# Re-timing of per-cycle tasks on the matrix, scalar and vector engines: compressed-attention stages, query/key splits and gate reads

A Trainium2 kernel in raw Bass, reviewed for correctness before it was run.

## The reference

~~~python
import math
import jax, jax.numpy as jnp
from jax import lax
import numpy as np
D_MODEL = 1024
BATCH = 1
SEQ = 512
DEPTH = 2
HEAD_DIM = 64
NSA_HEADS = 16
NSA_GROUPS = 2
NSA_HPG = NSA_HEADS // NSA_GROUPS
NSA_WIDTH = NSA_HEADS * HEAD_DIM
CMP_BLOCK = 32
CMP_STRIDE = 16
CMP_HIDDEN = 2 * HEAD_DIM
SEL_BLOCK = 64
SEL_TOPK = 8
WINDOW = 512
SEL_Q_BLOCK = 64
FOX_HEADS = 16
FOX_WIDTH = FOX_HEADS * HEAD_DIM
Q_BLOCK = 128
ROPE_THETA = 10000.0
RMS_EPS = 1e-6
NEG_INF = -1e30
FORCED_SCORE = 1e4
SPLITS = (
    NSA_WIDTH,
    3 * 2 * NSA_GROUPS * HEAD_DIM,
    3 * NSA_HEADS,
    NSA_WIDTH,
    FOX_WIDTH,
    FOX_WIDTH,
    FOX_WIDTH,
    FOX_HEADS,
    FOX_WIDTH,
    2 * D_MODEL,
)
IN_COLS = sum(SPLITS)
kernel_name = 'nsa_fox_gated_hybrid'
def rms_norm(x, g):
    xf = x.astype(jnp.float32)
    y = xf * lax.rsqrt(jnp.mean(xf * xf, axis=-1, keepdims=True) + RMS_EPS)
    return (y * g.astype(jnp.float32)).astype(x.dtype)
def rope_tables(T, dtype):
    inv = ROPE_THETA ** (-jnp.arange(0, HEAD_DIM, 2, dtype=jnp.float32) / HEAD_DIM)
    ang = jnp.arange(T, dtype=jnp.float32)[:, None] * inv[None, :]
    return jnp.cos(ang).astype(dtype), jnp.sin(ang).astype(dtype)
def rope(x, cos, sin):
    d2 = HEAD_DIM // 2
    shape = (1, x.shape[1]) + (1,) * (x.ndim - 3) + (d2,)
    c, s = cos.reshape(shape), sin.reshape(shape)
    x1, x2 = x[..., :d2], x[..., d2:]
    return jnp.concatenate([x1 * c - x2 * s, x2 * c + x1 * s], axis=-1)
def masked_softmax(s, mask):
    p = jax.nn.softmax(jnp.where(mask, s, NEG_INF), axis=-1)
    return jnp.where(mask, p, 0.0)
def compress(k, pe, w1, w2):
    T = k.shape[1]
    n_cmp = (T - CMP_BLOCK) // CMP_STRIDE + 1
    idx = np.arange(n_cmp)[:, None] * CMP_STRIDE + np.arange(CMP_BLOCK)[None, :]
    blk = k[:, idx] + pe[None, None, :, None, :]
    hid = jax.nn.silu(jnp.einsum('bnlgd,ldh->bngh', blk, w1.reshape(CMP_BLOCK, HEAD_DIM, CMP_HIDDEN)))
    return jnp.einsum('bngh,hd->bngd', hid, w2)
def nsa_mixer(q, kv, gate_logits, pe_k, w1_k, w2_k, pe_v, w1_v, w2_v, cos, sin):
    B, T = q.shape[0], q.shape[1]
    G, HPG, D = NSA_GROUPS, NSA_HPG, HEAD_DIM
    scale = D ** -0.5
    q = q.reshape(B, T, NSA_HEADS, D)
    kv = kv.reshape(B, T, 6, G, D)
    k_c, v_c, k_s, v_s, k_w, v_w = [kv[:, :, i] for i in range(6)]
    t = jnp.arange(T)
    k_cmp = compress(k_c, pe_k, w1_k, w2_k)
    v_cmp = compress(v_c, pe_v, w1_v, w2_v)
    n_cmp = k_cmp.shape[1]
    qg = q.reshape(B, T, G, HPG, D)
    s_cmp = jnp.einsum('btghd,bngd->bghtn', qg, k_cmp).astype(jnp.float32) * scale
    blk_end = jnp.arange(n_cmp) * CMP_STRIDE + CMP_BLOCK - 1
    cmp_mask = blk_end[None, :] <= t[:, None]
    p_cmp = masked_softmax(s_cmp, cmp_mask)
    o_cmp = jnp.einsum('bghtn,bngd->btghd', p_cmp.astype(v_cmp.dtype), v_cmp)
    n_sel = T // SEL_BLOCK
    ci = np.arange(n_cmp)[:, None] * CMP_STRIDE
    sj = np.arange(n_sel)[None, :] * SEL_BLOCK
    overlap = jnp.asarray(((ci < sj + SEL_BLOCK) & (ci + CMP_BLOCK > sj)).astype(np.float32))
    imp = jnp.einsum('bghtn,nj->bgtj', p_cmp, overlap)
    sel_ids = jnp.arange(n_sel)
    cur = t // SEL_BLOCK
    forced = (sel_ids[None, :] == 0) | (sel_ids[None, :] == cur[:, None]) | (sel_ids[None, :] == cur[:, None] - 1)
    valid = sel_ids[None, :] * SEL_BLOCK <= t[:, None]
    score = jnp.where(forced, FORCED_SCORE, jnp.where(valid, imp, -1.0))
    k_top = min(SEL_TOPK, n_sel)
    _, sel_idx = lax.top_k(score, k_top)
    qr = rope(q, cos, sin).reshape(B, T, G, HPG, D)
    kb = rope(k_s, cos, sin).reshape(B, n_sel, SEL_BLOCK, G, D).transpose(0, 3, 1, 2, 4)
    vb = v_s.reshape(B, n_sel, SEL_BLOCK, G, D).transpose(0, 3, 1, 2, 4)
    n_qs = T // SEL_Q_BLOCK
    q_chunks = jnp.moveaxis(qr.reshape(B, n_qs, SEL_Q_BLOCK, G, HPG, D), 1, 0)
    idx_chunks = jnp.moveaxis(sel_idx.reshape(B, G, n_qs, SEL_Q_BLOCK, k_top), 2, 0)
    t_chunks = t.reshape(n_qs, SEL_Q_BLOCK)
    bi = jnp.arange(B)[:, None, None, None]
    gi = jnp.arange(G)[None, :, None, None]
    def sel_step(args):
        qc, ic, tc = args
        kg = kb[bi, gi, ic]
        vg = vb[bi, gi, ic]
        s = jnp.einsum('bqghd,bgqnld->bghqnl', qc, kg).astype(jnp.float32) * scale
        tok = ic[..., None] * SEL_BLOCK + jnp.arange(SEL_BLOCK)
        mask = (tok <= tc[None, None, :, None, None])[:, :, None]
        p = masked_softmax(s.reshape(B, G, HPG, SEL_Q_BLOCK, k_top * SEL_BLOCK),
                           mask.reshape(B, G, 1, SEL_Q_BLOCK, k_top * SEL_BLOCK))
        p = p.reshape(B, G, HPG, SEL_Q_BLOCK, k_top, SEL_BLOCK)
        return jnp.einsum('bghqnl,bgqnld->bqghd', p.astype(vg.dtype), vg)
    o_slc = lax.map(sel_step, (q_chunks, idx_chunks, t_chunks))
    o_slc = jnp.moveaxis(o_slc, 0, 1).reshape(B, T, G, HPG, D)
    kwp = jnp.pad(rope(k_w, cos, sin), ((0, 0), (WINDOW, 0), (0, 0), (0, 0)))
    vwp = jnp.pad(v_w, ((0, 0), (WINDOW, 0), (0, 0), (0, 0)))
    n_qw = T // Q_BLOCK
    qw_chunks = jnp.moveaxis(qr.reshape(B, n_qw, Q_BLOCK, G, HPG, D), 1, 0)
    starts = jnp.arange(n_qw, dtype=jnp.int32) * Q_BLOCK
    def win_step(args):
        qc, s0 = args
        kc = lax.dynamic_slice_in_dim(kwp, s0, WINDOW + Q_BLOCK, axis=1)
        vc = lax.dynamic_slice_in_dim(vwp, s0, WINDOW + Q_BLOCK, axis=1)
        tq = s0 + jnp.arange(Q_BLOCK)
        sk = s0 - WINDOW + jnp.arange(WINDOW + Q_BLOCK)
        mask = (sk[None, :] <= tq[:, None]) & (sk[None, :] > tq[:, None] - WINDOW) & (sk[None, :] >= 0)
        s = jnp.einsum('bqghd,bkgd->bghqk', qc, kc).astype(jnp.float32) * scale
        p = masked_softmax(s, mask)
        return jnp.einsum('bghqk,bkgd->bqghd', p.astype(vc.dtype), vc)
    o_win = lax.map(win_step, (qw_chunks, starts))
    o_win = jnp.moveaxis(o_win, 0, 1).reshape(B, T, G, HPG, D)
    g = jax.nn.sigmoid(gate_logits).reshape(B, T, 3, G, HPG)[..., None]
    o = g[:, :, 0] * o_cmp + g[:, :, 1] * o_slc + g[:, :, 2] * o_win
    return o.reshape(B, T, NSA_WIDTH)
def fox_mixer(q, k, v, f_logits, b_f):
    B, T = q.shape[0], q.shape[1]
    H, D = FOX_HEADS, HEAD_DIM
    scale = D ** -0.5
    q = q.reshape(B, T, H, D)
    k = k.reshape(B, T, H, D)
    v = v.reshape(B, T, H, D)
    log_f = jax.nn.log_sigmoid(f_logits.astype(jnp.float32) + b_f.astype(jnp.float32))
    F = jnp.cumsum(log_f, axis=1).transpose(0, 2, 1)
    n_q = T // Q_BLOCK
    q_chunks = jnp.moveaxis(q.reshape(B, n_q, Q_BLOCK, H, D), 1, 0)
    F_chunks = jnp.moveaxis(F.reshape(B, H, n_q, Q_BLOCK), 2, 0)
    starts = jnp.arange(n_q, dtype=jnp.int32) * Q_BLOCK
    key_pos = jnp.arange(T)
    def fox_step(args):
        qc, Fq, s0 = args
        s = jnp.einsum('bqhd,bkhd->bhqk', qc, k).astype(jnp.float32) * scale
        s = s + Fq[..., None] - F[:, :, None, :]
        mask = key_pos[None, :] <= (s0 + jnp.arange(Q_BLOCK))[:, None]
        p = masked_softmax(s, mask)
        return jnp.einsum('bhqk,bkhd->bqhd', p.astype(v.dtype), v)
    o = lax.map(fox_step, (q_chunks, F_chunks, starts))
    return jnp.moveaxis(o, 0, 1).reshape(B, T, FOX_WIDTH)
def setup_inputs(seed: int = 0) -> dict:
    key = jax.random.key(seed)
    ks = jax.random.split(key, 14)
    f32 = jnp.float32
    def nrm(k, shape, scale):
        return jax.random.normal(k, shape, f32) * scale
    return {
        'x': nrm(ks[0], (BATCH, SEQ, D_MODEL), 1.0),
        'norm_g': 1.0 + nrm(ks[1], (DEPTH, D_MODEL), 0.01),
        'w_in': nrm(ks[2], (DEPTH, D_MODEL, IN_COLS), D_MODEL ** -0.5),
        'b_forget': jax.random.uniform(ks[3], (DEPTH, FOX_HEADS), f32, 1.0, 5.0),
        'cmp_pe_k': nrm(ks[4], (DEPTH, CMP_BLOCK, HEAD_DIM), 0.1),
        'cmp_w1_k': nrm(ks[5], (DEPTH, CMP_BLOCK * HEAD_DIM, CMP_HIDDEN), (CMP_BLOCK * HEAD_DIM) ** -0.5),
        'cmp_w2_k': nrm(ks[6], (DEPTH, CMP_HIDDEN, HEAD_DIM), CMP_HIDDEN ** -0.5),
        'cmp_pe_v': nrm(ks[7], (DEPTH, CMP_BLOCK, HEAD_DIM), 0.1),
        'cmp_w1_v': nrm(ks[8], (DEPTH, CMP_BLOCK * HEAD_DIM, CMP_HIDDEN), (CMP_BLOCK * HEAD_DIM) ** -0.5),
        'cmp_w2_v': nrm(ks[9], (DEPTH, CMP_HIDDEN, HEAD_DIM), CMP_HIDDEN ** -0.5),
        'w_proj_nsa': nrm(ks[10], (DEPTH, NSA_WIDTH, D_MODEL), NSA_WIDTH ** -0.5),
        'w_proj_fox': nrm(ks[11], (DEPTH, FOX_WIDTH, D_MODEL), FOX_WIDTH ** -0.5),
        'w_out': nrm(ks[12], (DEPTH, D_MODEL, D_MODEL), D_MODEL ** -0.5),
        'final_g': 1.0 + nrm(ks[13], (D_MODEL,), 0.01),
    }
def reference(x, norm_g, w_in, b_forget, cmp_pe_k, cmp_w1_k, cmp_w2_k, cmp_pe_v, cmp_w1_v, cmp_w2_v,
              w_proj_nsa, w_proj_fox, w_out, final_g):
    T = x.shape[1]
    cos, sin = rope_tables(T, x.dtype)
    split_at = np.cumsum(SPLITS)[:-1].tolist()
    for l in range(DEPTH):
        h = rms_norm(x, norm_g[l])
        proj = jnp.einsum('btd,dc->btc', h, w_in[l])
        q_a, kv_a, g_a, z_a, q_b, k_b, v_b, f_b, z_b, merge = jnp.split(proj, split_at, axis=-1)
        y_a = nsa_mixer(q_a, kv_a, g_a, cmp_pe_k[l], cmp_w1_k[l], cmp_w2_k[l],
                        cmp_pe_v[l], cmp_w1_v[l], cmp_w2_v[l], cos, sin) * jax.nn.silu(z_a)
        y_b = fox_mixer(q_b, k_b, v_b, f_b, b_forget[l]) * jax.nn.silu(z_b)
        r_a, r_b = jnp.split(merge, 2, axis=-1)
        merged = (jax.nn.sigmoid(r_a) * jnp.einsum('btc,cd->btd', y_a, w_proj_nsa[l])
                  + jax.nn.sigmoid(r_b) * jnp.einsum('btc,cd->btd', y_b, w_proj_fox[l]))
        x = x + jnp.einsum('btd,de->bte', merged, w_out[l])
    return rms_norm(x, final_g)
_drawn_inputs = setup_inputs
def setup_inputs(seed=0):
    import zlib
    import numpy as np
    out = dict(_drawn_inputs(seed))
    spreads = {}
    factors = {'norm_g': 8.0,
     'cmp_pe_k': 8.0,
     'cmp_w1_k': 2.826,
     'cmp_w2_k': 2.778,
     'cmp_pe_v': 4.951,
     'final_g': 5.485}
    for name, (base, spread) in spreads.items():
        noise = np.random.default_rng([zlib.crc32(name.encode()), seed]).standard_normal(out[name].shape)
        drawn = base * np.exp(spread * noise) if base else spread * noise
        out[name] = __import__('jax').numpy.asarray(drawn.astype(out[name].dtype))
    for name, factor in factors.items():
        out[name] = (out[name] * factor).astype(out[name].dtype)
    return out
~~~

## The kernel before

This version passed the check below.

Parts that the change does not touch are left out, as marked.

~~~python
from contextlib import ExitStack
import numpy as np
import concourse.bass as bass
from concourse import mybir
F32 = mybir.dt.float32
F32R = mybir.dt.float32r
ALU = mybir.AluOpType
ACT = mybir.ActivationFunctionType
AX_X = mybir.AxisListType.X
P = 128
T = 512
D = 1024
DEPTH = 2
HD = 64
HEADS = 16
PAIRS = HEADS // 2
GROUPS = 2
KT = D // P
QT = T // P
CMP_BLOCK, CMP_STRIDE = 32, 16
N_CMP = (T - CMP_BLOCK) // CMP_STRIDE + 1
N_PAD = 32
GF = 4 * HEADS
CJ = CMP_BLOCK // 2
NEG = -1.0e30
BIG = 3.0e38
SCALE = HD ** -0.5
EPS = 1e-6
C_QA = 0
C_KV = C_QA + D
C_G = C_KV + 3 * 2 * GROUPS * HD
C_ZA = C_G + 3 * HEADS
C_QB = C_ZA + D
C_KB = C_QB + D
C_VB = C_KB + D
C_F = C_VB + D
C_ZB = C_F + HEADS
C_RA = C_ZB + D
C_RB = C_RA + D
IN_COLS = C_RB + D
KV_UNITS = [(C_KV, P), (C_KV + P, P), (C_G, 3 * HEADS), (C_F, HEADS),
            (C_KV + 2 * P, P), (C_QA, P), (C_KV + 4 * P, P), (C_KV + 3 * P, P), (C_KV + 5 * P, P), (C_ZA, P)]
U_VALUES, U_CYCLE, U_MERGE, U_OUT, U_ALL = 9, 18, 56, 88, 96
V_CHUNKS = 4
CYCLE_UNITS = 5
CYCLE_STEPS = 24
S_ALL = CYCLE_STEPS * PAIRS
A_ALL = 6 * PAIRS
SM_RING = 5
CB_PARTS = 10
C_PLACE = 2 * CJ * P + 2 * HD + GROUPS * T + 2 * CJ * GROUPS * N_PAD + 4 * GROUPS * N_PAD
GAINS, PLACES = (DEPTH + 1) * KT, 2 * DEPTH * CJ
LAG_SCALE, LAG_PV = 1, 5
KEY_SLOT = 12
PT_COLS = 3 * 384 + T
def spread(total, busy):
    level = 0.0
    while sum(max(0.0, level - b) for b in busy) < total:
        level += 0.05
    cum, done = [], 0.0
    for b in busy:
        done += max(0.0, level - b)
        cum.append(min(total, int(done)))
    cum[-1] = total
# ... lines 65 to 71 left out
def narrow_lags(s):
    return () if s % 2 else (8, 7)
NSA_ORDER = [(0, 1), (0, 0), (1, 0), (0, 2), (0, 3), (1, 1), (1, 2), (1, 3)]
SCORE_COST = {(0, 0): 1.0, (1, 0): 0.0}
class Plan:
    def __init__(self, last=False):
        self.last = last
        self.slots = CYCLE_STEPS + (LAG_PV if last else 0)
        busy = [0.0] * self.slots
        for s in range(self.slots):
            for lags, cost in (((-1,), self.score_cost), (turn_lags(s), self.turn_cost),
                               (value_lags(s), self.value_cost)):
                for lag in lags:
                    if not last or s - lag < CYCLE_STEPS:
                        busy[s] += cost((s - lag) % CYCLE_STEPS)
        for s, cost in ((1, 2.0), (5, 2.0), (11, 1.0), (19, 1.0)):
            busy[s] += cost
        if last:
            busy = [b + 0.8 if KEY_SLOT <= s < CYCLE_STEPS else b for s, b in enumerate(busy)]
        self.cum = spread(24 * CYCLE_UNITS, busy)
        self.begin, self.end = {}, []
        for u in range(CYCLE_UNITS):
            first = next(s for s in range(self.slots) if self.cum[s] > 24 * u)
            self.begin.setdefault(first, []).append(u)
            self.end.append(next(s for s in range(self.slots) if self.cum[s] >= 24 * u + 24))
    @staticmethod
    def score_cost(n):
        if n < 2 * len(NSA_ORDER) and NSA_ORDER[n % 8][1] == 0:
            return SCORE_COST[NSA_ORDER[n % 8]]
        return (1.0, 1.0, 1.5, 2.0)[NSA_ORDER[n % 8][1] if n < 16 else n % QT]
    @staticmethod
# ... lines 103 to 107 left out
class Cycle:
    def __init__(self, l, i, g, first=False, last=False, next_g=None):
        self.l, self.i, self.g, self.first, self.last = l, i, g, first, last
        self.next_g = g if next_g is None else next_g
        self.plan = Plan(last)
        self.first_unit = l * U_ALL + U_CYCLE + CYCLE_UNITS * i
        self.nsa, self.fox = Pair(True, l, i, g), Pair(False, l, i, g)
    def unit(self, u):
        return divmod(self.first_unit + u, 2)
    def step(self, s):
        if s < 0:
            return None if self.first else (Pair(False, self.l, self.i - 1, self.g), 8 + s)
        if s < 16:
            return self.nsa, s
        if s < CYCLE_STEPS:
            return self.fox, s - 16
        return None if self.last else (Pair(True, self.l, self.i + 1, self.next_g), s - CYCLE_STEPS)
class Pair:
    def __init__(self, nsa, l, i, group):
        self.nsa, self.l, self.i, self.g = nsa, l, i, group
        self.steps = 16 if nsa else 8
        self.b = 0 if nsa else 1
        self.s0 = l * S_ALL + CYCLE_STEPS * i + (0 if nsa else 16)
        self.a0 = l * A_ALL + 6 * i + (0 if nsa else 4)
        self.r = l * (2 * PAIRS) + 2 * i + (0 if nsa else 1)
# ... lines 133 to 153 left out
def bass_trunk(nc, x, norm_g, w_in, b_forget, pe_k, w1_k, w2_k, pe_v, w1_v, w2_v, w_nsa, w_fox,
               w_out, final_g, rope_c, rope_s, out):
    ctx = ExitStack()
    with ctx:
        scope = [ctx]
        def sb(name, shape, dt=F32):
            return scope[-1].enter_context(nc.sbuf_tensor(name, shape, dt))
        def psum(name, shape):
            return ctx.enter_context(nc.psum_tensor(name, shape, F32))
        def sem(name):
            return ctx.enter_context(nc.semaphore(name))
# ... lines 165 to 282 left out
        x_dram = nc.dram_tensor("x_scratch", [P, KT, T], F32, kind="Internal").ap()
        f_dram = nc.dram_tensor("f_scratch", [HEADS, 2, T], F32R, kind="Internal").ap()
# ... lines 285 to 308 left out
        X_DVE, X_ACT = KT // 2, KT // 2
# ... lines 310 to 399 left out
        LATE, HALF = P * (KT - 2), D // 2
# ... lines 401 to 410 left out
        N_CONSTS = 12
        F_ROWS, F_OWN = slice(GF // 2, GF), slice(3 * HEADS, GF)
# ... lines 413 to 547 left out
        def _(pool):
# ... lines 549 to 575 left out
            def rotate(l, n, src, to=q_rope):
# ... lines 577 to 579 left out
                if n == 2:
                    pool.wait_ge(part_lo_done, l * 26 + 1)
                    apart(pool)
                pool.tensor_tensor(to[:, :], src[:, :], cosT[:, :], ALU.mult).then_inc(rope_parts, 1)
# ... lines 584 to 634 left out
            def body(cycle):
                plan, l, i = cycle.plan, cycle.l, cycle.i
                todo = {}
                def at(slot, what):
                    todo.setdefault(slot, []).append(what)
                at(0, lambda: bias_of(cycle.fox))
# ... lines 641 to 647 left out
                else:
                    at(plan.end[2] + 4, lambda: q_sin(l * 10 + 3 + i))
                    at(plan.end[2] + 5, lambda: q_sum(l * 10 + 3 + i))
                for s in range(max([plan.slots] + [k + 1 for k in todo])):
                    if s < plan.slots and s - LAG_SCALE < CYCLE_STEPS and cycle.step(s - LAG_SCALE):
                        scale_step(*cycle.step(s - LAG_SCALE))
                    for what in todo.get(s, []):
                        what()
            for l in range(DEPTH):
                if l == 0:
# ... lines 658 to 691 left out
        def _(act):
# ... lines 693 to 712 left out
            def swap_copy(c, places=range(4), c_prev=True, src=q_raw):
# ... lines 714 to 720 left out
                if 3 in places:
                    ins.then_inc(swap_done, 1)
            def q_round(heads, waits, src=q_rope):
                for s, value in waits:
                    act.wait_ge(s, value)
                for h in heads:
                    ins = act.activation(q_nsa[own(h), h, :], src[own(h), :], ACT.Copy)
                if 1 in heads:
                    ins.then_inc(part_hi_done, 1)
            def qf_round(waits):
# ... lines 731 to 735 left out
                ins.then_inc(part_hi_done, 1)
            def kf_round(waits, heads=(0, 1)):
                for s, value in waits:
                    act.wait_ge(s, value)
                for h in heads:
                    for rows in (own(h), other(h)):
                        ins = act.activation(kf_hi[rows, h, :], qk_raw[own(h), :], ACT.Copy)
                        if h == 0 and rows == other(0):
                            ins.then_inc(kf_first, 1)
                if 1 in heads:
                    ins.then_inc(part_hi_done, 1)
            def k_round(src, places, waits):
# ... lines 748 to 753 left out
            def v_round(n, to):
                act.wait_ge(v_turned, n + 1)
                act.activation(to, misc[:, :].rearrange("p (k s d) -> p s k d", k=QT, s=2),
                               ACT.Copy).then_inc(v_hi_done, 1)
            def z_tanh_of(r, b):
                act.wait_ge(z_raw_done, r + 2)
                act.wait_ge(z_done, r + 1)
# ... lines 761 to 765 left out
            def body(cycle):
                plan, l, i, nsa, fox = cycle.plan, cycle.l, cycle.i, cycle.nsa, cycle.fox
                todo = {}
                def at(slot, what):
                    todo.setdefault(slot, []).append(what)
                for slot, units in plan.begin.items():
                    for u in units:
                        at(slot, lambda u=u: split_hi(*cycle.unit(u + 1)))
                qk = 2 * (l * PAIRS + i)
                at(plan.end[0] + 2, lambda: qf_round([(qk_raw_done, qk + 1), (s_mm, nsa.s0 + 1)]))
                key = plan.end[1] + (1 if cycle.first else 0)
                at(key + 2, lambda: kf_round([(qk_raw_done, qk + 2)], (0,)))
                at(key + 4, lambda: kf_round([], (1,)))
                c = l * 10 + 3 + i
                if not cycle.last:
                    for lag, what in ((2, lambda: swap_copy(c, (0, 1))),
                                      (3, lambda: swap_copy(c, (2, 3))),
                                      (6, lambda: q_round((0,), [(rope_done, c + 1), (s_mm, fox.s0 + 1)])),
                                      (7, lambda: q_round((1,), []))):
                        at(plan.end[2] + lag, what)
                z = 2 if cycle.last else 3
                at(plan.end[z] + 4, lambda: z_tanh_of(fox.r, 1))
                if not cycle.first:
                    at(max(0, Plan().end[4] + 1 - CYCLE_STEPS) + 2, lambda: z_tanh_of(nsa.r, 0))
                def exp_step(pair, s):
                    t = pair.s0 + s
                    ring, width = t % SM_RING, P * (pair.at(s)[1] + 1)
                    act.wait_ge(s_max, t + 1)
                    act.activation(prob_of(ring)[:, 0:width], prob_of(ring)[:, 0:width], ACT.Exp,
                                   bias=row_max[:, ring:ring + 1], scale=-1.0,
                                   accum_out=row_sum[:, ring:ring + 1]).then_inc(s_exp, 1)
                def hi_step(pair, s):
                    a, qt = pair.at(s)
                    act.wait_ge(s_turned, pair.s0 + s + 1)
                    if pair.starts(s) and not (cycle.first and pair.nsa and a < 2):
                        act.wait_ge(pv_mm, pair.a0 + a - 1)
                    act.activation(pt_tiles(pt_hi, a, qt), turned_tiles(s, qt), ACT.Copy)\
                        .then_inc(pt_hi_done, 1)
                def lower_half(pair, h):
                    act.wait_ge(pv_mm, pair.a0 + pair.steps // QT // 2 * (h + 1))
                    act.activation(o_low[:, h, :], o_pair[HD:2 * HD, :], ACT.Copy, scale=0.5).then_inc(o_low_done, 1)
                if not cycle.first:
                    before = Pair(False, l, i - 1, cycle.g)
                    at(2, lambda: lower_half(before, 0))
                    at(6, lambda: lower_half(before, 1))
                at(14, lambda: lower_half(nsa, 0))
                at(22, lambda: lower_half(nsa, 1))
                if cycle.last:
                    at(CYCLE_STEPS + 2, lambda: lower_half(fox, 0))
                    at(CYCLE_STEPS + 6, lambda: lower_half(fox, 1))
                    at(plan.end[3] + 3, lambda: gate_tanh(l, 0, 0))
                if cycle.first:
                    at(2, lambda: z_tanh_of(2 * PAIRS * l, 0))
                m = nsa.m
                def cmp_exponent():
                    act.wait_ge(cmp_pool, 3 * m + 1)
                    act.activation(pc[:, :, :], pc[:, :, :], ACT.Exp, scale=SCALE).then_inc(cmp_exp, 1)
                def cmp_copy():
                    act.wait_ge(cmp_turned, m + 1)
                    for odd in range(2):
                        ins = act.activation(every_other(own(0), odd), turned_pc(odd), ACT.Copy)
                    ins.then_inc(cmp_pt_hi, 1)
                at(3, cmp_exponent)
                at(7, cmp_copy)
                for s in range(max([plan.slots] + [k + 1 for k in todo])):
                    if s < CYCLE_STEPS:
                        exp_step(*cycle.step(s))
                    for lag in turn_lags(s):
                        if s < plan.slots and s - lag < CYCLE_STEPS and cycle.step(s - lag):
                            hi_step(*cycle.step(s - lag))
                    for what in todo.get(s, []):
                        what()
            act.dma_start(gain_rows[0:KT * DEPTH, :], norm_g.rearrange("l (k p) -> (l k) p", p=P)).then_inc(gains_landed, 16)
            act.dma_start(gain_rows[KT * DEPTH:GAINS, :], final_g.rearrange("(k p) -> k p", p=P)).then_inc(gains_landed, 16)
            for a, pe in ((0, pe_k), (1, pe_v)):
                first = P - PLACES + a * DEPTH * CJ
                act.dma_start(gain_rows[first:first + DEPTH * CJ, :], pe.rearrange("l (j a) d -> (l j) (a d)", a=2)
                              ).then_inc(places_landed, 16)
            act.wait_ge(consts, 2)
# ... lines 845 to 1058 left out
        def _(dve):
            def split_lo(half, par, width=P):
                dve.wait_ge(w_hi_done, 2 * half + par + 1)
                dve.tensor_tensor(w_lo[:, par, :, 0:width], w_raw[:, par, :, 0:width],
# ... lines 1063 to 1098 left out
            def v_of(half, par, to, waits):
# ... lines 1100 to 1102 left out
                scaled(to, acc[par][:, :]).then_inc(v_raw_done, 1)
            def z_raw_of(half, par, r, b):
                dve.wait_ge(unit_mm, 2 * half + par + 1)
                dve.wait_ge(y_mul, r + 1)
                scaled(z_silu[:, b, :], acc[par][:, :]).then_inc(z_raw_done, 1)
            def gate_of(half, l, e, par):
                dve.wait_ge(unit_mm, 2 * half + par + 1)
                scaled(m_th[:, e % 2, par, :], acc[par][:, :]).then_inc(m_raw_done, 1)
            def q_cos(c):
                dve.wait_ge(raw_done, c + 1)
                dve.tensor_tensor(q_rope[:, :], q_raw[:, :], cosT[:, :], ALU.mult).then_inc(rope_parts, 1)
            def q_rest(parts, src=q_rope):
                dve.wait_ge(part_hi_done, parts + 1)
                for h in range(2):
                    ins = dve.tensor_tensor(q_nsa[other(h), h, :], src[own(h), :], q_nsa[own(h), h, :],
                                            ALU.subtract)
                ins.then_inc(part_lo_done, 1)
            def qf_rest(parts):
                dve.wait_ge(part_hi_done, parts + 1)
                for h in range(2):
                    ins = dve.tensor_tensor(q_fox[other(h), h, 0, :], qk_raw[own(h), :], q_fox[own(h), h, 0, :],
                                            ALU.subtract)
                ins.then_inc(part_lo_done, 1)
            def kf_rest(parts, heads=(0, 1), m=None):
                if 1 in heads:
                    dve.wait_ge(part_hi_done, parts + 1)
                else:
                    dve.wait_ge(kf_first, m + 1)
                for h in heads:
                    ins = dve.tensor_tensor(kf_lo[own(h), h, :], qk_raw[own(h), :], kf_hi[own(h), h, :],
                                            ALU.subtract)
                if 1 in heads:
                    ins.then_inc(part_lo_done, 1)
                else:
                    ins.then_inc(kf_first_lo, 1)
            def k_rest(src, places, parts):
                dve.wait_ge(part_hi_done, parts + 1)
                for h, (b, stream) in enumerate(places):
                    for rows in (own(h), other(h)):
                        ins = dve.tensor_tensor(kk_lo[rows, b, stream, :], src[own(h), :],
                                                kk_hi[own(h), b, stream, :], ALU.subtract)
                ins.then_inc(part_lo_done, 1)
            def v_rest(n, to, hi):
                dve.wait_ge(v_hi_done, n + 1)
                dve.tensor_tensor(to, misc[:, :].rearrange("p (k s d) -> p s k d", k=QT, s=2), hi,
                                  ALU.subtract).then_inc(v_lo_done, 1)
            def z_silu_of(r, b):
                dve.wait_ge(z_th_done, r + 1)
                dve.scalar_tensor_tensor(z_silu[:, b, :], z_th[:, :], 1.0, z_silu[:, b, :],
                                         ALU.add, ALU.mult).then_inc(z_done, 1)
            def body(cycle):
                plan, l, i, nsa, fox = cycle.plan, cycle.l, cycle.i, cycle.nsa, cycle.fox
                todo = {}
                def at(slot, what):
                    todo.setdefault(slot, []).append(what)
                parts = l * 26 + 3 + 3 * i
                qk = 2 * (l * PAIRS + i)
                z = 2 if cycle.last else 3
                for slot, units in plan.begin.items():
                    for u in units:
                        at(slot + 1, lambda u=u: split_lo(*cycle.unit(u + 1)))
                def qk_of(n):
                    half, par = cycle.unit(n)
                    dve.wait_ge(unit_mm, 2 * half + par + 1)
                    if n == 1 or not cycle.first:
                        dve.wait_ge(part_lo_done, parts + 1 if n == 1 else parts - 1)
                    scaled(qk_raw[:, :], acc[par][:, :]).then_inc(qk_raw_done, 1)
                at(plan.end[0] + 1, lambda: qk_of(0))
                at(plan.end[0] + 3, lambda: qf_rest(parts))
                key = plan.end[1] + (1 if cycle.first else 0)
                at(key + 1, lambda: qk_of(1))
                at(key + 3, lambda: kf_rest(parts + 1, (0,), nsa.m))
                at(key + 5, lambda: kf_rest(parts + 1, (1,)))
                if not cycle.last:
                    c = l * 10 + 3 + i
                    at(plan.end[2] + 1, lambda: raw_of(*cycle.unit(2), c, [(rope_done, c), (cmp_s, nsa.m + 1)]))
                    at(plan.end[2] + 4, lambda: q_cos(l * 10 + 3 + i))
                    at(plan.end[2] + 8, lambda: q_rest(parts + 2))
                at(plan.end[z] + 2, lambda: z_raw_of(*cycle.unit(z), fox.r, 1))
                at(plan.end[z] + 5, lambda: z_silu_of(fox.r, 1))
                if not cycle.first:
                    late = max(0, Plan().end[4] + 1 - CYCLE_STEPS)
                    at(late, lambda: z_raw_of(*cycle.unit(-1), nsa.r, 0))
                    at(late + 3, lambda: z_silu_of(nsa.r, 0))
                if cycle.last:
                    at(plan.end[3] + 1, lambda: gate_of(*cycle.unit(3)[:1], l, 0, 0))
                def max_step(pair, s):
                    t, qt, ring = pair.s0 + s, pair.at(s)[1], (pair.s0 + s) % SM_RING
                    width = P * (qt + 1)
                    bank, first = pair.score_place(s)
                    dve.wait_ge(s_mm, t + 1)
                    if not (cycle.first and pair.nsa and s < SM_RING):
                        dve.wait_ge(s_turned, t - SM_RING + 1)
                    apart(dve)
                    dve.tensor_tensor_reduce(prob_of(ring)[:, 0:width], scores[bank][:, first:first + width],
                                             causal[:, T - width:T], -SCALE, BIG, ALU.add, ALU.min,
                                             row_max[:, ring:ring + 1]).then_inc(s_max, 1)
                def invert_step(pair, s):
                    dve.wait_ge(s_exp, pair.s0 + s + 1)
                    ring = (pair.s0 + s) % SM_RING
                    dve.reciprocal(row_inv[:, ring:ring + 1], row_sum[:, ring:ring + 1]).then_inc(s_inv, 1)
                def lo_step(pair, s):
                    a, qt = pair.at(s)
                    dve.wait_ge(pt_hi_done, pair.s0 + s + 1)
                    dve.tensor_tensor(pt_tiles(pt_lo, a, qt), turned_tiles(s, qt), pt_tiles(pt_hi, a, qt),
                                      ALU.subtract).then_inc(pt_lo_done, 1)
                def head_output(pair, h):
                    dve.wait_ge(o_low_done, 2 * pair.r + h + 1)
                    y = y_all[0 if pair.nsa else 1][own(h), bass.ds(pair.i, 1), :]
                    dve.scalar_tensor_tensor(y, o_pair[0:HD, :].unsqueeze(1), 0.5, o_low[:, h:h + 1, :],
                                             ALU.mult, ALU.add).then_inc(o_read, 1)
                if not cycle.first:
                    before = Pair(False, l, i - 1, cycle.g)
                    at(3, lambda: head_output(before, 0))
                    at(7, lambda: head_output(before, 1))
                at(16, lambda: head_output(nsa, 0))
                at(23, lambda: head_output(nsa, 1))
                if cycle.last:
                    at(CYCLE_STEPS + 3, lambda: head_output(fox, 0))
                    at(CYCLE_STEPS + 6, lambda: head_output(fox, 1))
                m = nsa.m
                def cmp_top():
                    dve.wait_ge(cmp_s, m + 1)
                    flat = misc[:, 0:2 * QT * N_PAD].rearrange("p (a n) -> p a n", n=N_PAD)
                    mask = cmp_mask[:, :, :, :].rearrange("p q h n -> p (q h) n")
                    dve.tensor_tensor(pc[:, :, :], flat, mask, ALU.add).then_inc(cmp_dve, 1)
                    dve.wait_ge(cmp_dve, 4 * m + 1)
                    dve.tensor_reduce(pc_max[:, :], pc[:, :, :], AX_X, ALU.max).then_inc(cmp_dve, 1)
                def cmp_norm():
                    dve.wait_ge(cmp_exp, m + 1)
                    dve.tensor_reduce(pc_sum[:, :], pc[:, :, :], AX_X, ALU.add).then_inc(cmp_dve, 1)
                    dve.wait_ge(cmp_dve, 4 * m + 3)
                    dve.reciprocal(pc_inv[:, :], pc_sum[:, :]).then_inc(cmp_dve, 1)
                def cmp_rest():
                    dve.wait_ge(cmp_pt_hi, m + 1)
                    for odd in range(2):
                        ins = dve.tensor_tensor(every_other(own(1), odd), turned_pc(odd), every_other(own(0), odd),
                                                ALU.subtract)
                    ins.then_inc(cmp_pt_lo, 1)
                at(2, cmp_top)
                at(4, cmp_norm)
                at(8, cmp_rest)
                if cycle.first:
                    at(3, lambda: z_silu_of(2 * PAIRS * l, 0))
                for s in range(max([plan.slots] + [k + 1 for k in todo])):
                    def step(lag):
                        now = s < plan.slots and s - lag < CYCLE_STEPS
                        return cycle.step(s - lag) if now else None
                    if step(LAG_SCALE):
                        invert_step(*step(LAG_SCALE))
                    if step(0):
                        max_step(*step(0))
                    for lag in low_lags(s):
                        if step(lag):
                            lo_step(*step(lag))
                    for what in todo.get(s, []):
                        what()
            dve.memset(row_inv[:, 0:1], 0.0).then_inc(w_lo_done, 2)
            dve.memset(row_inv[:, 1:2], 0.0).then_inc(z_done, 1)
# ... lines 1262 to 1271 left out
            u_low(0, 0, x_places[0][:, :])
            split_lo(0, 0)
            u_low(0, 1, x_places[1][:, :])
            u_low(0, 2, x_places[2][:, :])
            turned_x(0)
            for k in range(3, KT):
                u_low(0, k, x_places[k][:, :])
            split_lo(0, 1)
            for k in (4, 2, 6):
                turned_x(k)
# ... lines 1282 to 1294 left out
            for l in range(DEPTH):
# ... lines 1296 to 1298 left out
                if l:
                    split_lo(*kv(1))
                    gf_lower()
                variance(l)
# ... lines 1303 to 1318 left out
                def hidden(a):
                    dve.wait_ge(c_th_done, 2 * l + a + 1)
                    dve.scalar_tensor_tensor(c_hid[:, a, :], c_th[:, a, :], 1.0, turned[a][:, 0:GROUPS * N_PAD],
                                             ALU.add, ALU.mult).then_inc(c_hid_done, 1)
                split_lo(*kv(4))
                if l == 0:
                    dve.wait_ge(rstd_spread, 1)
# ... lines 1326 to 1328 left out
                c_raw_of(1)
                split_lo(*kv(5))
                dve.wait_ge(gf_low_done, l + 1)
                dve.tensor_tensor(gf[:, :], o_pair[0:GF, :], gf_low[:, :], ALU.add).then_inc(gf_sum_done, 1)
# ... lines 1333 to 1339 left out
                dve.scalar_tensor_tensor(f_b[F_ROWS, :], f_a[F_ROWS, :], -1.0, f_a[F_ROWS, :],
                                         ALU.mult, ALU.max).then_inc(f_step, 1)
                raw_of(*kv(4), l * 10, [(rope_done, l * 10)] if l else [], bank=scores[0][:, :])
                dve.wait_ge(pads, 2 + 5 * l + 1)
                blocks(0)
                split_lo(*kv(6))
                blocks(1)
                raw_of(*kv(5), l * 10 + 1, [(rope_done, l * 10 + 1)])
# ... lines 1348 to 1354 left out
                dve.tensor_scalar(f_b[F_ROWS, :], f_b[F_ROWS, :], -1.0 / SCALE, None, ALU.mult).then_inc(f_step, 1)
                split_lo(*kv(7))
                dve.wait_ge(g_turned, l + 1)
                dve.tensor_scalar(gates[:, :, :], misc[:, 0:QT * 3 * HEADS].rearrange("p (q c) -> p q c", q=QT),
# ... lines 1359 to 1368 left out
                hidden(1)
                split_lo(*kv(8))
                q_rest(l * 26 + 1, q_turn)
                dve.wait_ge(f_exp, 3 * l + 3)
                dve.tensor_tensor(f_lo[F_ROWS, :], f_b[F_ROWS, :], f_hi[F_ROWS, :], ALU.subtract).then_inc(f_step, 1)
                v_of(*kv(7), z_silu[:, 0, :], [])
                split_lo(*kv(9))
                v_of(*kv(8), z_silu[:, 1, :], [])
                dve.wait_ge(pads, 2)
# ... lines 1378 to 1544 left out
        def _(pe):
# ... lines 1546 to 1591 left out
            def body(cycle):
                plan, l, i, nsa, fox = cycle.plan, cycle.l, cycle.i, cycle.nsa, cycle.fox
                extra = {}
                def score_step(pair, s, parts=(0, 1)):
                    a, qt = pair.at(s)
                    h, stream, branch = pair.atts()[a]
# ... lines 1598 to 1601 left out
                    both = pair.nsa and qt == 0
                    if s == 0 and 0 in parts:
                        pe.wait_ge(part_lo_done, l * 26 + 3 * pair.i + (3 if pair.nsa else 4))
                        if not pair.nsa:
                            pe.wait_ge(kf_first_lo, pair.m + 1)
                            pe.wait_ge(f_landed, 32 * (pair.m + 1))
                    if s == QT and not pair.nsa and 0 in parts:
                        pe.wait_ge(part_lo_done, l * 26 + 3 * pair.i + 5)
                    if s == 0 and cycle.first and pair is nsa:
                        pe.wait_ge(vf_lo_done, 2 * QT * l + QT)
                    if 0 in parts and not (cycle.first and pair is nsa and s < 2):
                        pe.wait_ge(s_max, pair.s0 + s - (2 if pair.nsa and s % 8 == 3 else 1))
                    if both:
# ... lines 1615 to 1620 left out
                    q_with = q_nsa[:, h, cols] if pair.nsa else q_fox[:, h, 1, cols]
                    if 0 in parts:
                        pe.matmul(to, q_hi, k_hi, start=True, stop=False)
                    if 1 in parts:
                        pe.matmul(to, q_with, k_lo, start=False, stop=True).then_inc(s_mm, 2 if both else 1)
                def turn_step(pair, s, scored=None, ended=None):
                    qt = pair.at(s)[1]
                    if scored:
                        score_step(*scored, parts=(0,))
                    if ended:
                        value_narrow(*ended, 0)
# ... lines 1632 to 1636 left out
                    for kt in range(qt + 1):
# ... lines 1638 to 1641 left out
                        if kt == 0 and scored:
                            score_step(*scored, parts=(1,))
                        if kt == 0 and ended:
                            value_narrow(*ended, 1)
# ... lines 1646 to 1662 left out
                def value_narrow(pair, a, m):
# ... lines 1664 to 1668 left out
                    if m:
                        ins.then_inc(pv_mm, 1)
                def cmp_scores():
                    pe.wait_ge(raw_done, l * 10 + 3 + i)
                    pe.wait_ge(cb_ready, CB_PARTS * l + 2)
# ... lines 1674 to 1676 left out
                    for qt in range(QT):
                        ins = pe.matmul(misc[:, 64 * qt:64 * qt + 64], q_raw[:, P * qt:P * qt + P],
                                        kcb[:, nsa.g, :], start=True, stop=True)
                    ins.then_inc(cmp_s, 1)
                def cmp_turn():
                    pe.wait_ge(cmp_pool, 3 * nsa.m + 3)
                    apart(pe)
                    for j in range(QT // 2):
                        ins = pe.transpose(misc[:, P * j:P * j + P],
                                           pc[:, 4 * j:4 * j + 4, :].rearrange("p h n -> p (h n)"), ident[:, :])
                    ins.then_inc(cmp_turned, 1)
                def cmp_values(h):
                    if h == 0:
                        pe.wait_ge(cmp_pt_lo, nsa.m + 1)
                    pe.matmul(o_pair[:, :], vcb[:, nsa.g, h, :], pc_t[:, :], start=False, stop=False)
                for slot, what in ((1, cmp_scores), (5, cmp_turn), (11, lambda: cmp_values(0)),
                                   (19, lambda: cmp_values(1))):
                    extra.setdefault(slot, []).insert(0, what)
                def ending(s, lags):
                    for lag in lags:
                        now = cycle.step(s - lag) if s - lag < CYCLE_STEPS else None
                        if now and now[0].ends(now[1]):
                            return now[0], now[0].at(now[1])[0]
                    return None
                for s in range(plan.slots):
                    if ending(s, value_lags(s)):
                        extra.setdefault(s, []).append(lambda now=ending(s, value_lags(s)): value_step(*now))
                def ended_at(s):
                    return ending(s, narrow_lags(s))
                if cycle.first:
                    score_step(nsa, 0)
                done = 0
                for s in range(max([plan.slots] + [k + 1 for k in extra])):
                    scored = cycle.step(s + 1) if s < CYCLE_STEPS else None
                    narrow = scored and not scored[0].nsa and scored[0].starts(scored[1])
                    now = cycle.step(s) if s < CYCLE_STEPS else None
                    begun = now if now and not now[0].nsa and now[0].starts(now[1]) else None
                    turns = [cycle.step(s - lag) for lag in turn_lags(s) if s < plan.slots and s - lag < CYCLE_STEPS]
                    turns = [step for step in turns if step]
                    for n, step in enumerate(turns):
# ... lines 1717 to 1723 left out
                    while done < want:
                        u = done // 24
                        stop = min(want, 24 * u + 24)
                        unit_piece(done - 24 * u, stop - 24 * u, *cycle.unit(u), free=bank_read(cycle, u))
                        done = stop
                    for what in extra.get(s, []):
                        what()
                if cycle.last:
                    value_narrow(fox, 1, 0)
                    value_narrow(fox, 1, 1)
            def run_in(n):
                for _ in range(n):
# ... lines 1736 to 1776 left out
            for l in range(DEPTH):
# ... lines 1778 to 1840 left out
                def values(n):
# ... lines 1842 to 1844 left out
                    w_of = [w[:, par, :, :].rearrange("p (k j) c -> p k (j c)", k=2) for w in (w_hi, w_lo)]
                    pe.wait_ge(w_lo_done, unit + 3)
                    for t in range(QT):
                        bank, cols = values_banks(part)[t], slice(P * t, P * t + P)
# ... lines 1849 to 1942 left out
_INS = ["x", "norm_g", "w_in", "b_forget", "cmp_pe_k", "cmp_w1_k", "cmp_w2_k", "cmp_pe_v", "cmp_w1_v",
# ... lines 1944 to 1950 left out
def kernel(**inputs):
# ... lines 1952 to 1955 left out
    for name in _INS:
        a = np.ascontiguousarray(inputs[name])
        arrays[f"in_{name}_dram"] = a
        args.append(nc.dram_tensor(f"in_{name}_dram", a.shape, mybir.dt.from_np(a.dtype), kind="ExternalInput").ap())
    for name, a in zip(("rope_cos", "rope_sin"), rope_tables()):
        arrays[f"in_{name}_dram"] = a
        args.append(nc.dram_tensor(f"in_{name}_dram", a.shape, mybir.dt.from_np(a.dtype), kind="ExternalInput").ap())
    args.append(nc.dram_tensor("out_0_dram", (1, T, D), F32, kind="ExternalOutput").ap())
# ... lines 1964 to 1967 left out
~~~

## The change

The kernel runs each layer as eight cycles of 24 attention steps, with projection units and small tasks placed at numbered slots in the compute engines' instruction streams. This version moves the compressed-attention transpose, copies and value product to later slots. It splits the low-part computation of the fox query into one task per head and shifts the weight splits, the key low part and the z-gate reads by a slot or two. The aim is to spread the vector and scalar work so that fewer steps wait, with the semaphore protocol left as it was.

~~~diff
--- before.py
+++ after.py
@@ -83,9 +83,9 @@
                                (value_lags(s), self.value_cost)):
                 for lag in lags:
                     if not last or s - lag < CYCLE_STEPS:
                         busy[s] += cost((s - lag) % CYCLE_STEPS)
-        for s, cost in ((1, 2.0), (5, 2.0), (11, 1.0), (19, 1.0)):
+        for s, cost in ((1, 2.0), (7, 2.0), (13, 1.0), (19, 1.0)):
             busy[s] += cost
         if last:
             busy = [b + 0.8 if KEY_SLOT <= s < CYCLE_STEPS else b for s, b in enumerate(busy)]
         self.cum = spread(24 * CYCLE_UNITS, busy)
@@ -783,11 +783,11 @@
                                       (6, lambda: q_round((0,), [(rope_done, c + 1), (s_mm, fox.s0 + 1)])),
                                       (7, lambda: q_round((1,), []))):
                         at(plan.end[2] + lag, what)
                 z = 2 if cycle.last else 3
-                at(plan.end[z] + 4, lambda: z_tanh_of(fox.r, 1))
+                at(plan.end[z] + 2, lambda: z_tanh_of(fox.r, 1))
                 if not cycle.first:
-                    at(max(0, Plan().end[4] + 1 - CYCLE_STEPS) + 2, lambda: z_tanh_of(nsa.r, 0))
+                    at(max(0, Plan().end[4] + 1 - CYCLE_STEPS) + 3, lambda: z_tanh_of(nsa.r, 0))
                 def exp_step(pair, s):
                     t = pair.s0 + s
                     ring, width = t % SM_RING, P * (pair.at(s)[1] + 1)
                     act.wait_ge(s_max, t + 1)
@@ -825,9 +825,9 @@
                     for odd in range(2):
                         ins = act.activation(every_other(own(0), odd), turned_pc(odd), ACT.Copy)
                     ins.then_inc(cmp_pt_hi, 1)
                 at(3, cmp_exponent)
-                at(7, cmp_copy)
+                at(10, cmp_copy)
                 for s in range(max([plan.slots] + [k + 1 for k in todo])):
                     if s < CYCLE_STEPS:
                         exp_step(*cycle.step(s))
                     for lag in turn_lags(s):
@@ -1116,14 +1116,15 @@
                 for h in range(2):
                     ins = dve.tensor_tensor(q_nsa[other(h), h, :], src[own(h), :], q_nsa[own(h), h, :],
                                             ALU.subtract)
                 ins.then_inc(part_lo_done, 1)
-            def qf_rest(parts):
+            def qf_rest(parts, heads):
                 dve.wait_ge(part_hi_done, parts + 1)
-                for h in range(2):
+                for h in heads:
                     ins = dve.tensor_tensor(q_fox[other(h), h, 0, :], qk_raw[own(h), :], q_fox[own(h), h, 0, :],
                                             ALU.subtract)
-                ins.then_inc(part_lo_done, 1)
+                if 1 in heads:
+                    ins.then_inc(part_lo_done, 1)
             def kf_rest(parts, heads=(0, 1), m=None):
                 if 1 in heads:
                     dve.wait_ge(part_hi_done, parts + 1)
                 else:
@@ -1159,30 +1160,31 @@
                 qk = 2 * (l * PAIRS + i)
                 z = 2 if cycle.last else 3
                 for slot, units in plan.begin.items():
                     for u in units:
-                        at(slot + 1, lambda u=u: split_lo(*cycle.unit(u + 1)))
+                        at(slot + (2 if u else 1), lambda u=u: split_lo(*cycle.unit(u + 1)))
                 def qk_of(n):
                     half, par = cycle.unit(n)
                     dve.wait_ge(unit_mm, 2 * half + par + 1)
                     if n == 1 or not cycle.first:
                         dve.wait_ge(part_lo_done, parts + 1 if n == 1 else parts - 1)
                     scaled(qk_raw[:, :], acc[par][:, :]).then_inc(qk_raw_done, 1)
                 at(plan.end[0] + 1, lambda: qk_of(0))
-                at(plan.end[0] + 3, lambda: qf_rest(parts))
+                at(plan.end[0] + 3, lambda: qf_rest(parts, (0,)))
+                at(plan.end[0] + 5, lambda: qf_rest(parts, (1,)))
                 key = plan.end[1] + (1 if cycle.first else 0)
                 at(key + 1, lambda: qk_of(1))
-                at(key + 3, lambda: kf_rest(parts + 1, (0,), nsa.m))
+                at(key + (4 if cycle.first else 5), lambda: kf_rest(parts + 1, (0,), nsa.m))
                 at(key + 5, lambda: kf_rest(parts + 1, (1,)))
                 if not cycle.last:
                     c = l * 10 + 3 + i
                     at(plan.end[2] + 1, lambda: raw_of(*cycle.unit(2), c, [(rope_done, c), (cmp_s, nsa.m + 1)]))
                     at(plan.end[2] + 4, lambda: q_cos(l * 10 + 3 + i))
                     at(plan.end[2] + 8, lambda: q_rest(parts + 2))
-                at(plan.end[z] + 2, lambda: z_raw_of(*cycle.unit(z), fox.r, 1))
+                at(plan.end[z] + 1, lambda: z_raw_of(*cycle.unit(z), fox.r, 1))
                 at(plan.end[z] + 5, lambda: z_silu_of(fox.r, 1))
                 if not cycle.first:
-                    late = max(0, Plan().end[4] + 1 - CYCLE_STEPS)
+                    late = max(0, Plan().end[4] + 1 - CYCLE_STEPS) + 1
                     at(late, lambda: z_raw_of(*cycle.unit(-1), nsa.r, 0))
                     at(late + 3, lambda: z_silu_of(nsa.r, 0))
                 if cycle.last:
                     at(plan.end[3] + 1, lambda: gate_of(*cycle.unit(3)[:1], l, 0, 0))
@@ -1213,9 +1215,9 @@
                                              ALU.mult, ALU.add).then_inc(o_read, 1)
                 if not cycle.first:
                     before = Pair(False, l, i - 1, cycle.g)
                     at(3, lambda: head_output(before, 0))
-                    at(7, lambda: head_output(before, 1))
+                    at(8, lambda: head_output(before, 1))
                 at(16, lambda: head_output(nsa, 0))
                 at(23, lambda: head_output(nsa, 1))
                 if cycle.last:
                     at(CYCLE_STEPS + 3, lambda: head_output(fox, 0))
@@ -1240,9 +1242,9 @@
                                                 ALU.subtract)
                     ins.then_inc(cmp_pt_lo, 1)
                 at(2, cmp_top)
                 at(4, cmp_norm)
-                at(8, cmp_rest)
+                at(12, cmp_rest)
                 if cycle.first:
                     at(3, lambda: z_silu_of(2 * PAIRS * l, 0))
                 for s in range(max([plan.slots] + [k + 1 for k in todo])):
                     def step(lag):
@@ -1688,9 +1690,9 @@
                 def cmp_values(h):
                     if h == 0:
                         pe.wait_ge(cmp_pt_lo, nsa.m + 1)
                     pe.matmul(o_pair[:, :], vcb[:, nsa.g, h, :], pc_t[:, :], start=False, stop=False)
-                for slot, what in ((1, cmp_scores), (5, cmp_turn), (11, lambda: cmp_values(0)),
+                for slot, what in ((1, cmp_scores), (7, cmp_turn), (13, lambda: cmp_values(0)),
                                    (19, lambda: cmp_values(1))):
                     extra.setdefault(slot, []).insert(0, what)
                 def ending(s, lags):
                     for lag in lags:
~~~

## The check

The check is the build for the chip, then a run in the instruction-level simulator with its race detector on. The run must end, and the outputs must be finite and agree with the reference within bounds. The ways it can end:

A. it passes
B. a data race: two accesses to the same memory (SBUF, PSUM or DRAM) that nothing orders, a PSUM bank conflict among them
C. a semaphore race: a wait that different increments can meet, or an increment or clear that is not ordered with a wait and can change what the wait sees
D. deadlock or hang: instructions wait on each other for ever, whether the build finds the cycle, the simulator stops, or the run times out
E. NaN or inf turns up in an output or on the way
F. wrong values: finite, but they differ from the reference by more than the check allows
G. a read of memory that was never written or still holds another tile's data, or an access out of bounds
H. the build refuses the kernel: no space, an operand or instruction that the hardware rules do not allow, or a check of the builder such as low-precision accumulation
I. the chip stops the program with an error

## The review, before the run

Every move keeps its semaphores. The main risk is therefore program order: a task moved behind a wait that needs that task's own result.

**Compressed branch: safe.** `cmp_turn` is at PE slot 7, `cmp_copy` at ACT 10, `cmp_rest` at DVE 12 and `cmp_values(0)` at PE 13. Each waits on its predecessor (`cmp_turned`, `cmp_pt_hi`, `cmp_pt_lo`), and the slots increase. In the code shown, `misc` is next written by the following cycle's `cmp_scores`. PE issues that after `cmp_values(0)`, which waited for `cmp_pt_lo`. `cmp_values(0)` must fall inside head 0's accumulation in `o_pair`. `narrow_lags` puts the narrow products that close the head at slot 14, so slot 13 is still inside.

**`head_output(before, 1)` at DVE 8: safe.** The next value product into `o_pair` should come near PE slot 10.

**z path: safe.** `z_raw_of` at `end[z]+1`, `z_tanh_of` at +2 and `z_silu_of` at +5 are in order. The nsa set lands at slots 1, 3 and 4. PE reuses that accumulator bank only for unit 1, around slot 5. The waits on `z_raw_done`, `z_done` and `y_mul` are unchanged.

**`split_lo` at +2: safe.** A unit lasts four or more slots, so unit u+1 still has its low weights in time.

**`qf_rest` per head: counts hold, order is tight.** `part_lo_done` still rises once, with head 1. `qk_of(1)` waits for `parts + 1` on the same engine, so head 1 must come first. In a regular plan `end[0]` is about 5 and `end[1]` about 9. Both tasks then land in slot 10, and `qf_rest(parts, (1,))` was registered first. In the first cycle `qk_of(1)` is one slot later.

**`kf_rest(parts + 1, (0,), nsa.m)`: least trusted.** It is the only producer of `kf_first_lo`. PE's first fox score waits `pe.wait_ge(kf_first_lo, pair.m + 1)`. DVE's slot 16 runs `max_step` for that score, waiting `s_mm`, before the slot's `todo` list. The task must therefore sit at DVE slot 15 or earlier. It is now at `end[1]+5` in every cycle: `key + 4` with `key = end[1]+1` in the first, `key + 5` elsewhere. So `end[1]` must be at most 10.

The turn and value lags and costs are not shown. The following assumes turn lags (4, 3) and value lags (6, 5) on even slots, 0.5 per transposed tile and 4.5 per ended value product.
- Regular plan: the level is about 8.85. About 44 pieces are done after slot 8 and 53 after slot 9, so `end[1]` = 9 and the task is at slot 14. This is fine.
- Last plan (`i` = 7): the 120 pieces spread over 29 slots and the level drops to about 8.05. Slots 0 to 9 carry about 35.5 of other work, so only about 45 pieces are done after slot 9. Slot 10 holds a value product and seven transposed tiles, and gives nothing. Slot 11 brings the total to about 51, so `end[1]` = 11.

Varying the tile cost from 0 to 1 and the value cost from 0 to 10 keeps the total after slot 10 below about 47, short of 48. The `KEY_SLOT = 12` bump points the same way: it exists to pull the key unit in just before slot 12.

In the last cycle the task therefore moves from slot 14 to slot 16. DVE stops in `max_step` on `s_mm >= fox.s0 + 1`. PE cannot issue that score without `kf_first_lo`, and the increment sits behind the stopped DVE instruction. ACT then stops on `s_max`, and nothing breaks the cycle. It happens in layer 0, cycle 7. `key + 4` would have landed at slot 15 and been legal.

**Memory and numerics: safe.** `kf_lo`, `qk_raw` and `q_fox` keep their write-after-read ordering through `part_hi_done`, `kf_first` and `part_lo_done`. No shape, dtype or arithmetic changes.

Chances: A 14%, B 3%, C 2%, D 76%, E 0.5%, F 2%, G 1%, H 1%, I 0.5%.

Forecast: D.

## The result

The version deadlocked.

~~~text
DeadlockException: Deadlock detected!
simulate(): machine quiescent with 11 timeline(s) still parked — deadlock:
  core 0 I-13967: parked on SemWait { wait: SyncWait { sync_type: semaphore, id: 104, ant_name: Some("kf_first_lo"), wait_mode: sem_ge_imm, wait_value: Some(8), wait_reg: None }, receive_overhead_ns: 12 }
  core 0 I-1445: parked on SemWait { wait: SyncWait { sync_type: semaphore, id: 177, ant_name: Some("s_inv"), wait_mode: sem_ge_imm, wait_value: Some(185), wait_reg: None }, receive_overhead_ns: 8 }
  core 0 I-257: parked on SemWait { wait: SyncWait { sync_type: semaphore, id: 125, ant_name: Some("w_lo_done"), wait_mode: sem_ge_reg, wait_value: None, wait_reg: Some("SP_tmp_254") }, receive_overhead_ns: 0 }
  core 0 I-3689: parked on DeviceAcquire { device: Engine { engine: Activation, component: WAIT_STAGE }, role: OTHER, parts: DeviceParts { mask: 65535, mode: 0 } }
  core 0 I-3689: parked on SemWait { wait: SyncWait { sync_type: semaphore, id: 175, ant_name: Some("s_max"), wait_mode: sem_ge_imm, wait_value: Some(185), wait_reg: None }, receive_overhead_ns: 8 }
  core 0 I-3691: parked on DeviceAcquire { device: Engine { engine: Activation, component: WAIT_STAGE }, role: OTHER, parts: DeviceParts { mask: 65535, mode: 0 } }
  core 0 I-3693: parked on DeviceAcquire { device: Engine { engine: Activation, component: WAIT_STAGE }, role: OTHER, parts: DeviceParts { mask: 65535, mode: 0 } }
  core 0 I-3695: parked on DeviceAcquire { device: Engine { engine: Activation, component: WAIT_STAGE }, role: OTHER, parts: DeviceParts { mask: 65535, mode: 0 } }
  core 0 I-3697: parked on DeviceAcquire { device: Engine { engine: Activation, component: WAIT_STAGE }, role: OTHER, parts: DeviceParts { mask: 65535, mode: 0 } }
  core 0 I-7680: parked on SemWait { wait: SyncWait { sync_type: semaphore, id: 174, ant_name: Some("s_mm"), wait_mode: sem_ge_imm, wait_value: Some(185), wait_reg: None }, receive_overhead_ns: 11 }
  Core 0: DVE waits for PE, PE waits for DVE.
  The program has branches, so an instruction said to be still to come may never run.
  Core 0: DVE is stuck at I-7680 (EventSemaphore, just before kernel.py:1199): s_mm (Sem174) is 184 and must be >= 185. PE I-13972 (Matmult, kernel.py:1627) would add 1, but comes 4 instructions after I-13967, where PE is stuck; 183 more instructions would add to it.
[cut]
~~~

## The repair

A later version passed the same check. Against the failing version:

~~~diff
--- before.py
+++ after.py
@@ -1167,19 +1167,19 @@
                     dve.wait_ge(unit_mm, 2 * half + par + 1)
                     if n == 1 or not cycle.first:
                         dve.wait_ge(part_lo_done, parts + 1 if n == 1 else parts - 1)
                     scaled(qk_raw[:, :], acc[par][:, :]).then_inc(qk_raw_done, 1)
                 at(plan.end[0] + 1, lambda: qk_of(0))
                 at(plan.end[0] + 3, lambda: qf_rest(parts, (0,)))
                 at(plan.end[0] + 5, lambda: qf_rest(parts, (1,)))
                 key = plan.end[1] + (1 if cycle.first else 0)
                 at(key + 1, lambda: qk_of(1))
-                at(key + (4 if cycle.first else 5), lambda: kf_rest(parts + 1, (0,), nsa.m))
+                at(key + (4 if cycle.first or cycle.last else 5), lambda: kf_rest(parts + 1, (0,), nsa.m))
                 at(key + 5, lambda: kf_rest(parts + 1, (1,)))
                 if not cycle.last:
                     c = l * 10 + 3 + i
                     at(plan.end[2] + 1, lambda: raw_of(*cycle.unit(2), c, [(rope_done, c), (cmp_s, nsa.m + 1)]))
                     at(plan.end[2] + 4, lambda: q_cos(l * 10 + 3 + i))
                     at(plan.end[2] + 8, lambda: q_rest(parts + 2))
                 at(plan.end[z] + 1, lambda: z_raw_of(*cycle.unit(z), fox.r, 1))
                 at(plan.end[z] + 5, lambda: z_silu_of(fox.r, 1))
                 if not cycle.first:
~~~

## Why

**The fault.** In the vector engine's `body`, the low part of key head 0 was moved from `key + 3` to `at(key + (4 if cycle.first else 5), lambda: kf_rest(parts + 1, (0,), nsa.m))`. That task holds the only printed increment of `kf_first_lo`. In the last cycle of a layer the move places it behind a vector-engine wait that cannot be met without its own increment.

**Which trip.** The vector engine is parked in `max_step`, on `dve.wait_ge(s_mm, t + 1)` with value 185, so `t` is 184. A fox pair has `s0 = l * S_ALL + CYCLE_STEPS * i + 16`. With `l = 0` and `i = 7` this is 24 · 7 + 16 = 184. The stuck step is the first fox step of layer 0's last cycle, which is slot 16.

**Code order.**
- On the vector engine, slot 16 runs `max_step(*step(0))` before the slot's `todo` list. A task registered at slot 16 sits behind the wait for `s_mm` ≥ 185.
- On the matrix engine, the score for step 16 is taken up at slot 16 through `begun`, in that slot's first `turn_step`. Before its matmuls it executes `pe.wait_ge(kf_first_lo, pair.m + 1)`, which the message shows as a wait for 8. The matmul that would raise `s_mm` comes later in the same stream: "comes 4 instructions after I-13967, where PE is stuck".

The matrix engine therefore waits for a vector task that comes after the vector engine's present wait. The vector engine waits for a matmul that comes after the matrix engine's present wait. That is the tool's "DVE waits for PE, PE waits for DVE." The scalar engine's wait for `s_max` ≥ 185 and the wait for `s_inv` ≥ 185 follow from the same unfinished step.

**The arithmetic.** In the last cycle `cycle.first` is false, so `key` is `plan.end[1]`. The failing task is at `end[1] + 5` and the repaired one at `end[1] + 4`. The task must sit at slot 15 or earlier. Failure at +5 gives `end[1]` ≥ 11, and the pass at +4 gives `end[1]` ≤ 11. Together the runs fix `end[1]` = 11 for the last plan: slot 16 failed and slot 15 passed.

The other cycles use `Plan()` without `last`. They keep `end[1] + 5` in the repaired version, the first cycle as `key + 4` with `key = end[1] + 1`. They pass, so their `end[1]` is at most 10.

**The repair.** Its only altered line uses offset 4 when `cycle.first or cycle.last`. The increment then stands before slot 16's `max_step` in program order, so the cycle of waits is gone. This is a cure and does not merely quiet the check, but the last cycle has no slot to spare.

The repair leaves everything else in the change as it was: the compressed-branch slots, the per-head `qf_rest`, the `split_lo` delays, the z-gate moves and `head_output` at 8. With all of them in place the repaired version passed.

**Not settled.** `turn_cost`, `value_cost` and part of `spread` are not printed. The runs do not tell whether the new `busy` entries moved `end[1]` in the last plan. In the last cycle the old offset of 3 kept within slot 15 for any `end[1]` up to 12. The last cycle of layer 1 has the same plan and offset and should stop in the same way, but the run ended before it.

## On a chip

The fault would also hang a chip: both waits are real semaphore waits in in-order instruction streams, and each needed increment lies behind the other engine's wait, so the run would end in a timeout. This rests on the code and on the Trainium skill's "Debugging Trainium Hangs", which names unsatisfiable semaphore waits as a cause of kernel hangs; no chip run is shown.

## The review in hindsight

The review was right in the letter, the line, the layer and the cycle. The deciding step was reading the vector loop's order inside a slot: "DVE's slot 16 runs `max_step` for that score, waiting `s_mm`, before the slot's `todo` list." From it came the bound that the task must sit at slot 15 or earlier, hence `end[1]` at most 10.

It then worked the last plan apart from the regular one and reached `end[1]` = 11, the value that the failing and repaired runs together fix. It also noted that `key + 4` would be legal there, which is the repair.

The route to 11 used assumed lags and costs, which the review said were not shown. Its piece counts per slot remain unconfirmed; the resulting slot, 11, is confirmed. The remark that the `KEY_SLOT` bump "exists to pull the key unit in just before slot 12" is a guess at purpose, and the argument does not need it.

## What to carry to other kernels

When a task is moved later in a hand-ordered engine stream, find every consumer of its semaphore on other engines, then the first instruction on the task's own engine that waits, directly or through other engines, for those consumers or for anything behind them in their streams. The task must stand before that instruction, and within one slot the order of steps and tasks counts. Where the slot comes from a computed plan, check the bound for each variant of the plan: here the same offset was legal in the other cycles and one slot too late in the last.
